# A change to a kernel

A Trainium2 kernel in raw Bass. Each change is traced through the code before it is run; then its result is given, and at the end why.

## The inputs

From the reference program:

~~~python
D_MODEL = 2048
BATCH = 1
SEQ = 256
DEPTH = 1
CHUNK = 64
M_HEADS = 4
M_QK_DIM = 128
M_V_DIM = 256
M_CONV = 4
A_HEADS = 8
A_HEAD_DIM = 128
A_PAST_CHUNKS = 8
A_MAX_REL = 128
D_FF = 5632
FFN_CONV = 3
EPS = 1e-6
NEG = -1e30
M_QK = M_HEADS * M_QK_DIM
M_V = M_HEADS * M_V_DIM
A_W = A_HEADS * A_HEAD_DIM
SPLITS = (M_QK, M_QK, M_V, M_V, M_HEADS, M_HEADS, A_W, A_W, A_W, D_MODEL, D_MODEL)
PROJ_WIDTH = sum(SPLITS)
kernel_name = "hybrid_mlstm_chunkattn_convffn"
_drawn_inputs = setup_inputs
def setup_inputs(seed: int = 0) -> dict:
    key = jax.random.key(seed)
    ks = jax.random.split(key, 24)
    f32 = jnp.float32
    def nrm(k, shape, scale):
        return jax.random.normal(k, shape, f32) * scale
    return {
        "x": nrm(ks[0], (BATCH, SEQ, D_MODEL), 1.0),
        "norm_mix": 1.0 + nrm(ks[1], (DEPTH, D_MODEL), 0.02),
        "w_in": nrm(ks[2], (DEPTH, D_MODEL, PROJ_WIDTH), D_MODEL ** -0.5),
        "conv_qk_w": nrm(ks[3], (DEPTH, M_CONV, 2 * M_QK), M_CONV ** -0.5),
        "conv_qk_b": nrm(ks[4], (DEPTH, 2 * M_QK), 0.02),
        "b_igate": nrm(ks[5], (DEPTH, M_HEADS), 0.1),
        "b_fgate": jnp.linspace(3.0, 6.0, M_HEADS, dtype=f32)[None, :] + nrm(ks[6], (DEPTH, M_HEADS), 0.1),
        "m_norm": 1.0 + nrm(ks[7], (DEPTH, M_V), 0.02),
        "rel_bias": nrm(ks[8], (DEPTH, A_HEADS, 2 * A_MAX_REL + 1), 0.5),
        "gate_bias": nrm(ks[9], (DEPTH, 2, D_MODEL), 0.02),
        "w_branch_m": nrm(ks[10], (DEPTH, M_V, D_MODEL), M_V ** -0.5),
        "w_branch_a": nrm(ks[11], (DEPTH, A_W, D_MODEL), A_W ** -0.5),
        "w_out": nrm(ks[12], (DEPTH, D_MODEL, D_MODEL), D_MODEL ** -0.5),
        "norm_ffn": 1.0 + nrm(ks[13], (DEPTH, D_MODEL), 0.02),
        "w_up": nrm(ks[14], (DEPTH, D_MODEL, 2 * D_FF), D_MODEL ** -0.5),
        "conv_ffn_w": nrm(ks[15], (DEPTH, FFN_CONV, D_FF), FFN_CONV ** -0.5),
        "conv_ffn_b": nrm(ks[16], (DEPTH, D_FF), 0.02),
        "w_down": nrm(ks[17], (DEPTH, D_FF, D_MODEL), D_FF ** -0.5),
        "norm_final": 1.0 + nrm(ks[18], (D_MODEL,), 0.02),
    }
def setup_inputs(seed=0):
    import zlib
    import numpy as np
    out = dict(_drawn_inputs(seed))
    spreads = {}
    factors = {'norm_mix': 4.713,
     'conv_qk_b': 64.0,
     'b_igate': 200.0,
     'm_norm': 22.757,
     'gate_bias': 8.0,
     'norm_ffn': 10.454,
     'conv_ffn_b': 15.061,
     'norm_final': 22.861}
    for name, (base, spread) in spreads.items():
        noise = np.random.default_rng([zlib.crc32(name.encode()), seed]).standard_normal(out[name].shape)
        drawn = base * np.exp(spread * noise) if base else spread * noise
        out[name] = __import__('jax').numpy.asarray(drawn.astype(out[name].dtype))
    for name, factor in factors.items():
        out[name] = (out[name] * factor).astype(out[name].dtype)
    return out
~~~

## The kernel

This version passes the check below. Parts that the changes do not touch are left out, as marked.

~~~python
from contextlib import ExitStack
import concourse.bass as bass
from concourse import mybir
F32 = mybir.dt.float32
F32R = mybir.dt.float32r
ALU = mybir.AluOpType
ACT = mybir.ActivationFunctionType
AX_X = mybir.AxisListType.X
P = 128
CHUNK = 64
EPS = 1e-6
BIG = 1e30
COLS = 256
TILE_K = 8
AHEAD = 2
HALF_K = TILE_K // 2
RAW_SLOTS = 4
HALF_SLOTS = 2 * AHEAD
WARM_UP = 26
class OwnSteps:
    def __init__(self, eng, sem):
        self.eng, self.sem, self.base, self.count = eng, sem, 0, 0
    def add(self, ins):
        ins.then_inc(self.sem, 1)
        self.count += 1
    def settle(self):
        self.eng.wait_ge(self.sem, self.base + self.count)
    def enter(self, i, per):
        self.loop_base, self.per = self.base + self.count, per
        self.base, self.count = self.loop_base + i * per, 0
    def leave(self, times):
        assert self.count == self.per, (self.count, self.per)
        self.base, self.count = self.loop_base + times * self.per, 0
def hybrid_block(nc, x, norm_mix, w_in, conv_qk_w, conv_qk_b, b_igate, b_fgate, m_norm, rel_bias, gate_bias,
                 w_branch_m, w_branch_a, w_out, norm_ffn, w_up, conv_ffn_w, conv_ffn_b, w_down, norm_final, out):
    _, S, D = x.shape
    D_FF = w_down.shape[1]
    M_H = b_igate.shape[1]
    M_V = m_norm.shape[1]
    M_QK = conv_qk_w.shape[2] // 2
    DK, DV = M_QK // M_H, M_V // M_H
    A_H = rel_bias.shape[1]
    A_W = w_branch_a.shape[1]
    DH = A_W // A_H
    REL = rel_bias.shape[2]
    A_MAX_REL = REL // 2
    TT = S // P
    KD, KV, KF = D // P, M_V // P, D_FF // P
# ... lines 49 to 51 left out
    at = 0
# ... lines 53 to 57 left out
    DOWN_TILES = [TILE_K] * (KF // TILE_K) + [KF % TILE_K]
    NDT = len(DOWN_TILES)
    M_IT, A_IT, G_IT, B_IT, O_IT, U_IT, D_IT = 2, A_H // 2, 2, 4, 4, D_FF // COLS, 4
# ... lines 61 to 66 left out
    LAST_TILE, LAST_GROUP = t, g
    A_GATES = 3 * A_IT
    def place(name, i):
        t0, g0, tiles, groups = seg[name]
        return t0 + i * tiles, g0 + i * groups
    tpad = nc.dram_tensor("tpad_scratch", (A_H, 3 * P), F32, kind="Internal")
    x2_dram = nc.dram_tensor("x2_scratch", (P, KD * S), F32, kind="Internal").ap()
    with ExitStack() as ctx:
        def sb(name, shape, dt=F32):
            return ctx.enter_context(nc.sbuf_tensor(name, shape, dt))
        def sem(name):
            return ctx.enter_context(nc.semaphore(name))
        def region(kib, *sets):
            made = []
            for one in sets:
                with ExitStack() as s:
                    made += [s.enter_context(nc.sbuf_tensor(n, shape, dt)) for n, shape, dt in one]
            ctx.enter_context(nc.sbuf_tensor(f"hold_{made[0].name}", [P, kib * 256], F32))
            return made
# ... lines 86 to 89 left out
        stages = region(
# ... lines 91 to 103 left out
            [("hm_values", [P, KV, 2 * S], F32), ("mo_sum", [P, 2, 2, S], F32), ("conv_in", [P, 2, S + 4], F32),
             ("hold_f", [P, hm_size - 4 * S - 2 * (S + 4)], F32),
             ("mv", [P, TT, 2 * DV], F32), ("conv_out", [P, 2, S], F32), ("mq", [P, 2, S], F32), ("mk", [P, 2, S], F32),
             ("decay", [P, 2, 3 * P], F32), ("mprobs", [P, 2, 3 * P], F32), ("inv", [P, 2, S], F32),
             ("hval", [P, 2, 2, S], F32), ("hsq", [P, 2, 2, S], F32), ("pick", [M_H, M_H, P], F32),
             ("g_row", [M_H, S], F32), ("m_row", [M_H, S], F32), ("future", [P, P], F32)],
            [("hold_g", [P, 2 * hm_size + TT * 2 * DV + 6 * S], F32), ("wif_parts", [P, KD, 2, P], F32R)],
            [("act_parts", [P, KF, 2 * S], F32R), ("u_conv_in", [P, 2, S + 2], F32), ("u_conv_out", [P, 2, S], F32),
             ("u_silu", [P, 2, S], F32)])
        named = {r.name: r for r in stages}
        hm_parts, ha_parts, gates, merged_parts = (named[n] for n in ("hm_parts", "ha_parts", "gates", "merged_parts"))
        hm_values = named["hm_values"]
        x_rows, wif_raw, wif_parts, x_again, x_stage = (named[n] for n in ("x_rows", "wif_raw", "wif_parts", "x_again", "x_stage"))
# ... lines 117 to 119 left out
        scores, probs_t, mo_sum, conv_in, mv = (named[n] for n in ("scores", "probs_t", "mo_sum", "conv_in", "mv"))
        conv_out, mq, mk, decay, mprobs = (named[n] for n in ("conv_out", "mq", "mk", "decay", "mprobs"))
        inv, hval, hsq, pick, g_row, m_row = (named[n] for n in ("inv", "hval", "hsq", "pick", "g_row", "m_row"))
        future = named["future"]
        act_parts, u_conv_in, u_conv_out, u_silu = (named[n] for n in ("act_parts", "u_conv_in", "u_conv_out", "u_silu"))
        ident = sb("ident", [P, P])
        ones = sb("ones", [P, S])
        lows = sb("lows", [P, 2, 2, S])
        sums = sb("sums", [P, 2, 2, S])
# ... lines 129 to 134 left out
        main = ctx.enter_context(nc.psum_tensor("main", [P, 2, 2, 512], F32))
        aux = ctx.enter_context(nc.psum_tensor("aux", [P, 4, 512], F32))
        def row_bank(f):
            return aux[:, f, :] if f < 4 else main[:, f // 2 - 2, f % 2, :]
# ... lines 139 to 145 left out
        hi_ready, lo_ready, half_used, low_copied, group_summed = (
            sem(n) for n in ("hi_ready", "lo_ready", "half_used", "low_copied", "group_summed"))
        pool_const, wif_hi, wif_lo, vec_t, vec_ready, rel_pad = (
            sem(n) for n in ("pool_const", "wif_hi", "wif_lo", "vec_t", "vec_ready", "rel_pad"))
# ... lines 150 to 154 left out
        first_tap, conv_done, mqk_ready, mqk_done, decay_ready, mprob_ready, mnum_done, floor_ready = (
            sem(n) for n in ("first_tap", "conv_done", "mqk_ready", "mqk_done", "decay_ready", "mprob_ready",
                            "mnum_done", "floor_ready"))
        h_ready, hsq_ready, mss_done, mrms_ready, mo_ready, hm_ready, hm_hi, hm_lo, eps_ready, inv_ready = (
            sem(n) for n in ("h_ready", "hsq_ready", "mss_done", "mrms_ready", "mo_ready", "hm_ready", "hm_hi", "hm_lo",
                            "eps_ready", "inv_ready"))
        a_scored, a_max, a_exp, a_prob, a_turned, a_copied, a_out, ha_hi, ha_lo, gate_done = (
            sem(n) for n in ("a_scored", "a_max", "a_exp", "a_prob", "a_turned", "a_copied", "a_out", "ha_hi", "ha_lo",
                            "gate_done"))
        merged_ready, merged_hi, merged_lo, xs_copied, x2_sq, h2_hi, h2_lo, acc_ready, ss_done, rms_ready, r_ready = (
            sem(n) for n in ("merged_ready", "merged_hi", "merged_lo", "xs_copied", "x2_sq", "h2_hi", "h2_lo",
                            "acc_ready", "ss_done", "rms_ready", "r_ready"))
        u_scaled, u_tap, u_conv, u_act, u_silu_done, act_hi, act_lo = (
            sem(n) for n in ("u_scaled", "u_tap", "u_conv", "u_act", "u_silu_done", "act_hi", "act_lo"))
        x3_ready, x3_sq, x3_final, fin_ss, fin_rms, fin_r, rows_turned, rows_a, rows_v = (
            sem(n) for n in ("x3_ready", "x3_sq", "x3_final", "fin_ss", "fin_rms", "fin_r", "rows_turned", "rows_a",
                            "rows_v"))
        act_own, dve_own, pool_own = sem("act_own"), sem("dve_own"), sem("pool_own")
        V_MIX, V_FFN, V_FIN, V_CW, V_CB, V_MN, V_GB = 0, 16, 32, 48, 80, 88, 96
        V_UW, V_UB = P, P + 3 * KF
        def vcol(c):
            return vec[:, bass.ds(c, 1)]
        def turn_bank(k):
            return (main[:, 1, k % 6, :] if k % 6 < 2 else aux[:, k % 6 - 2, :])[:, 0:S]
        diag = r_bc[:].rearrange("p (t q) -> p t q", t=TT)
        block = ctx.enter_context(nc.Block())
        def tile_rows(j_in_seg, name):
            return DOWN_TILES[j_in_seg % NDT] if name == "D" else TILE_K
        @block.sync
        def _(sp):
            xr = x[0].rearrange("(t p) d -> p t d", p=P)
            sp.dma_start(vec_rows[V_MIX:V_MIX + KD, 0, :], norm_mix[0].rearrange("(r p) -> r p", p=P)).then_inc(mix_in, 16)
            for k in range(2 * TT):
                tt, half = k % 2, slice(k // 2 * (D // 2), (k // 2 + 1) * (D // 2))
                sp.dma_start(x_rows[:, tt, half], xr[:, tt, half]).then_inc(x_in[k], 16)
            def load(n, j, w, k0, kn, col):
                if not (isinstance(n, int) and n < RAW_SLOTS):
                    sp.wait_ge(lo_ready, 2 * (n - RAW_SLOTS + 1))
                src = w[0, k0 * P:(k0 + kn) * P, bass.ds(col, COLS)].rearrange("(k p) c -> p k c", p=P)
                sp.dma_start(raw[:, j % RAW_SLOTS, 0:kn, :], src).then_inc(w_loaded[j % RAW_SLOTS], 16)
            def load_group(n, j, w, col, count=2):
                for k in range(count):
                    load(n + k, j + k, w, k * TILE_K, TILE_K, col)
            def load_vectors():
                for r0, ap in ((V_FFN, norm_ffn[0].rearrange("(r p) -> r p", p=P)),
                               (V_FIN, norm_final.rearrange("(r p) -> r p", p=P)),
                               (V_CW, conv_qk_w[0].rearrange("k (r p) -> (k r) p", p=P)),
                               (V_CB, conv_qk_b[0].rearrange("(r p) -> r p", p=P)), (V_MN, m_norm[0].rearrange("(r p) -> r p", p=P)),
                               (V_GB, gate_bias[0].rearrange("k (r p) -> (k r) p", p=P))):
                    sp.dma_start(vec_rows[r0:r0 + ap.shape[0], 0, :], ap).then_inc(vec_in, 16)
                cw = conv_ffn_w[0].rearrange("k (r p) -> (k r) p", p=P)
                sp.dma_start(vec_rows[0:2 * KF, 1, :], cw[0:2 * KF, :]).then_inc(vec_in, 16)
                sp.dma_start(vec_rows[0:KF, 2, :], cw[2 * KF:3 * KF, :]).then_inc(vec_in, 16)
                sp.dma_start(vec_rows[KF:2 * KF, 2, :], conv_ffn_b[0].rearrange("(r p) -> r p", p=P)).then_inc(vec_in, 16)
# ... lines 209 to 245 left out
            for f in range(8):
                tt, q = f % 2, f // 2
                sp.wait_ge(rows_a if f % 2 == 0 else rows_v, f // 2 + 1)
                sp.dma_start(outr[:, tt, q * 512:(q + 1) * 512], rows_out[:, tt, q * 512:(q + 1) * 512]).then_inc(rows_stored, 16)
            sp.wait_ge(rows_stored, 8 * 16)
        @block.gpsimd
        def _(pool):
# ... lines 253 to 255 left out
            nc.gpsimd.affine_select(out=ident[:], in_=ident[:], compare_op=ALU.not_equal, fill=1.0, base=0,
                                    pattern=[[-1, P]], channel_multiplier=1).then_inc(pool_const, 1)
            own.add(nc.gpsimd.memset(wif_raw[:], 0.0))
            own.settle()
            wi = w_in[0].rearrange("(k p) c -> p k c", p=P)
            with nc.allow_non_contiguous_dma(reason="four columns of each gate"):
                pool.dma_start(wif_raw[:, :, 0:M_H], wi[:, :, offset["mi"]:offset["mi"] + M_H]).then_inc(wif_in, 16)
                pool.dma_start(wif_raw[:, :, 32:32 + M_H], wi[:, :, offset["mf"]:offset["mf"] + M_H]).then_inc(wif_in, 16)
                pool.dma_start(if_bias[0:M_H, 0:1], b_igate.rearrange("a h -> h a")).then_inc(wif_in, 16)
                pool.dma_start(if_bias[32:32 + M_H, 0:1], b_fgate.rearrange("a h -> h a")).then_inc(wif_in, 16)
            pool.dma_start(rel_rows[:, 0:REL], rel_bias[0]).then_inc(rel_in, 16)
            for buf, value in ((future, 0.0), (pick, 0.0), (ones, 1.0)):
                own.add(nc.gpsimd.memset(buf[:], value))
            own.settle()
            nc.gpsimd.affine_select(out=future[:], in_=future[:], compare_op=ALU.is_ge, fill=BIG, base=0,
                                    pattern=[[1, P]], channel_multiplier=-1).then_inc(pool_const, 1)
            nc.gpsimd.affine_select(out=pick[:], in_=pick[:], compare_op=ALU.not_equal, fill=1.0, base=0,
                                    pattern=[[-1, M_H], [0, P]], channel_multiplier=1).then_inc(pool_const, 1)
            pool.wait_ge(rel_pad, 1)
            pool.dma_start(tpad.ap(), rel_rows[:]).then_inc(tpad_out, 16)
            pool.wait_ge(tpad_out, 16)
            pool.wait_ge(x_turned, KD)
            pool.wait_ge(wif_lo, 1)
            for b in range(2):
                src = bass.AP(tensor=tpad, offset=1 + P * b, ap=[[1, P], [3 * P, A_H], [1, P]])
                pool.dma_start(hankel[:, :, b, :], src).then_inc(hankel_in, 16)
            pool.wait_ge(hankel_in, 32)
            for part, b in ((0, 0), (1, 1), (2, 0)):
                own.add(nc.gpsimd.tensor_copy(bias_qk[:, :, part * P:(part + 1) * P], hankel[:, :, b, ::-1]))
            own.settle()
            for part in (0, 2):
                nc.gpsimd.memset(bias_qk[0:CHUNK, :, part * P + CHUNK:(part + 1) * P], -BIG).then_inc(bias_ready, 1)
            for i in range(M_IT):
                for h in range(2):
                    pool.wait_ge(inv_ready, i + 1)
                    own.add(nc.gpsimd.tensor_tensor(hval[:, h], hval[:, h], inv[:, h:h + 1, :].to_broadcast([P, 2, S]), ALU.mult))
                    own.settle()
                    pool.wait_ge(mo_ready, 2 * i + h + 1)
                    nc.gpsimd.tensor_tensor(hm_values[:, 4 * i + 2 * h:4 * i + 2 * h + 2, 0:S], hval[:, h],
                                            mo_sum[:, h], ALU.mult).then_inc(hm_ready, 1)
            for half in range(2):
                pool.wait_ge(merged_ready, (half + 1) * B_IT)
                for tt in range(TT):
                    pool.dma_start(x_again[:, half * B_IT:(half + 1) * B_IT, tt, :],
                                   x[0, tt * P:(tt + 1) * P, half * (D // 2):(half + 1) * (D // 2)].rearrange(
                                       "p (m c) -> p m c", c=COLS)).then_inc(x_again_in[half], 16)
            with pool.Fori(0, O_IT) as i:
                _, g = place("O", i)
                for c in range(2):
                    pool.wait_ge(group_summed, g + c + 1)
                    pool.dma_start(x2_dram[:, bass.ds((2 * i + c) * 2 * S, 2 * S)],
                                   sums[:, c].rearrange("p a s -> p (a s)")).then_inc(x2_stored[c], 16)
            for c in range(2):
                pool.wait_ge(x2_stored[c], O_IT * 16)
            pool.wait_ge(half_used, 2 * seg["D"][0])
            pool.dma_start(x3[:].rearrange("p k s -> p (k s)"), x2_dram).then_inc(x3_in, 16)
        @block.scalar
        def _(act):
            own = OwnSteps(act, act_own)
            A = nc.scalar.activation
            def ahead(name, i, j):
                t0, _, tiles, _ = seg[name]
                slot, kh = (j + AHEAD) % RAW_SLOTS, tile_rows(j + AHEAD, name) // 2
                act.wait_ge(w_loaded[slot], 16 * ((t0 + j + AHEAD) // RAW_SLOTS + 1) + i * (16 * tiles // RAW_SLOTS))
                for f in range(2):
                    act.wait_ge(half_used, 2 * (t0 + j) + f + 1 + i * (2 * tiles))
                    A(parts[:, (2 * j + f) % HALF_SLOTS, 0:kh, 0, :], raw[:, slot, f * kh:(f + 1) * kh, :],
                      ACT.Copy).then_inc(hi_ready, 1)
            def copy_low(name, i, c, last_j, scale=1.0):
                t0, g0, tiles, groups = seg[name]
                act.wait_ge(half_used, 2 * (t0 + last_j + 1) + i * (2 * tiles))
                A(lows[:, c % 2], main[:, c % 2, :, S:2 * S], ACT.Copy, scale=scale).then_inc(low_copied, 1)
            def summed(name, i, c):
                _, g0, _, groups = seg[name]
                act.wait_ge(group_summed, g0 + c + 1 + i * groups)
# ... lines 331 to 354 left out
            def gates_low():
                act.wait_ge(if_done, 1)
                A(if_low_sb[:], aux[0:64, 0, S:2 * S], ACT.Copy).then_inc(if_low, 1)
            def gates_log():
                act.wait_ge(z_ready, 1)
                own.add(A(abs_row[:], z_row[:], ACT.Abs))
                own.settle()
                own.add(A(log_row[:], abs_row[:], ACT.Exp, scale=-1.0))
                own.settle()
                A(log_row[:], log_row[:], ACT.Ln, bias=1.0).then_inc(log_term, 1)
            def turn_c():
                act.wait_ge(c_turned, 1)
                A(ccol, aux[:, 1, 0:TT * M_H], ACT.Copy).then_inc(c_ready, 1)
            for i in range(M_IT):
                def first_taps(which):
                    summed("M", i, which)
                    for c in range(2):
                        ch = M_H * which + 2 * i + c
                        A(conv_out[:, c, :], conv_in[:, c, 4:4 + S], ACT.Identity, scale=vcol(V_CW + 3 * 8 + ch),
                          bias=vcol(V_CB + ch)).then_inc(first_tap, 1)
                def conv_silu(which):
                    act.wait_ge(conv_done, 2 * i + which + 1)
                    A((mq, mk)[which][:], conv_out[:], ACT.Silu).then_inc(mqk_ready, 1)
                def decays():
                    for h in range(2):
                        act.wait_ge(mqk_done, 2 * i + h + 1)
                        hd = 2 * i + h
                        own.add(A(decay[:, h, 0:S], aux[:, 2 + h, 0:S], ACT.Exp, bias=ccol[:, hd:hd + 1], scale=-1.0))
                        A(decay[:, h, S:S + P], aux[:, 2 + h, S:S + P], ACT.Exp, bias=ccol[:, M_H + hd:M_H + hd + 1],
                          scale=-1.0).then_inc(decay_ready, 1)
# ... lines 385 to 433 left out
            def gate(name, i, c, index):
                summed(name, i, c)
                for k in range(2):
                    A(gates[:, bass.ds(2 * index + k, 1), :], sums[:, 0, k:k + 1, :], ACT.Sigmoid,
                      bias=vcol(2 * index + k + V_GB)).then_inc(gate_done, 1)
# ... lines 439 to 467 left out
            with act.Fori(0, G_IT) as i:
                for c in range(2):
                    ahead("G", i, 2 * c)
                    for k in range(2):
                        both, values = (buf[:, bass.ds(4 * i + 2 * c + k, 1), :] for buf in (hm_parts, hm_values))
                        A(both[:, :, S:2 * S], values[:, :, 0:S], ACT.Copy,
                          scale=vcol(4 * i + 2 * c + k + V_MN)).then_inc(hm_hi, 1)
                    ahead("G", i, 2 * c + 1)
                    copy_low("G", i, c, 2 * c + 1)
                    gate("G", i, c, 2 * i + c + A_GATES)
            act.wait_ge(ha_lo, A_IT)
            with act.Fori(0, B_IT) as i:
                for c in range(2):
# ... lines 481 to 484 left out
                    act.wait_ge(merged_ready, 2 * i + c + 1)
                    A(merged_parts[:, bass.ds(4 * i + 2 * c, 2), 0:S], sums[:, 0], ACT.Copy).then_inc(merged_hi, 1)
            act.wait_ge(x_again_in[0], TT * 16)
            with act.Fori(0, O_IT) as i:
                for c in range(2):
                    A(x_stage[:].rearrange("p t (o c) -> p o t c", o=1), x_again[:, bass.ds(2 * i + c, 1), :, :], ACT.Copy).then_inc(xs_copied, 1)
                    ahead("O", i, 2 * c)
                    ahead("O", i, 2 * c + 1)
                    copy_low("O", i, c, 2 * c + 1)
                    summed("O", i, c)
                    for k in range(2):
                        A(h_parts[:, bass.ds(4 * i + 2 * c + k, 1), 0:S], sums[:, c, k:k + 1, :], ACT.Copy,
                          scale=vcol(4 * i + 2 * c + k + V_FFN)).then_inc(h2_hi, 1)
                    A(squares[:], sums[:, c], ACT.Square).then_inc(x2_sq, 1)
                act.wait_ge(x_again_in[1], TT * 16)
            def up(i, first):
# ... lines 501 to 515 left out
                act.wait_ge(u_act, i + 1)
                A(act_parts[:, bass.ds(2 * i, 2), 0:S], sums[:, 1], ACT.Copy).then_inc(act_hi, 1)
            up(0, True)
            with act.Fori(1, U_IT) as i:
                up(i, False)
            def down(i, last):
                for c in range(2):
                    for k in range(NDT):
                        j = NDT * c + k
                        if not (last and j >= 2 * NDT - AHEAD):
                            ahead("D", i, j)
                    copy_low("D", i, c, NDT * (c + 1) - 1)
                    act.wait_ge(x3_ready, 2 * i + c + 1)
                    A(squares[:], x3[:, bass.ds(4 * i + 2 * c, 2), :], ACT.Square).then_inc(x3_sq, 1)
# ... lines 530 to 540 left out
        def _(dve):
            own = OwnSteps(dve, dve_own)
            V = nc.vector
            def ahead(name, i, j):
                t0, _, tiles, _ = seg[name]
                slot, kh = (j + AHEAD) % RAW_SLOTS, tile_rows(j + AHEAD, name) // 2
                for f in range(2):
                    dve.wait_ge(hi_ready, 2 * (t0 + j + AHEAD) + f + 1 + i * (2 * tiles))
                    place = parts[:, (2 * j + f) % HALF_SLOTS, 0:kh]
                    V.tensor_tensor(place[:, :, 1, :], raw[:, slot, f * kh:(f + 1) * kh, :],
                                    place[:, :, 0, :].bitcast(F32), ALU.subtract).then_inc(lo_ready, 1)
            def add_group(name, i, c, dst, scale=1.0):
                _, g0, _, groups = seg[name]
                dve.wait_ge(low_copied, g0 + c + 1 + i * groups)
                V.scalar_tensor_tensor(dst, main[:, c % 2, :, 0:S], scale, lows[:, c % 2], ALU.mult, ALU.add).then_inc(group_summed, 1)
            def summed(name, i, c):
                _, g0, _, groups = seg[name]
                dve.wait_ge(group_summed, g0 + c + 1 + i * groups)
# ... lines 559 to 582 left out
            def gate_rows():
                dve.wait_ge(if_low, 1)
                own.add(V.tensor_tensor(if_sum[:], aux[0:64, 0, 0:S], if_low_sb[:], ALU.add))
                own.settle()
                own.add(V.tensor_scalar(li_row[:], if_sum[0:M_H, :], if_bias[0:M_H, 0:1], None, ALU.add))
                V.tensor_scalar(z_row[:], if_sum[32:32 + M_H, :], if_bias[32:32 + M_H, 0:1], None, ALU.add).then_inc(z_ready, 1)
            def running_rows():
                dve.wait_ge(log_term, 1)
                own.add(V.scalar_tensor_tensor(z_row[:], z_row[:], 0.0, log_row[:], ALU.min, ALU.subtract))
                own.settle()
                dve.wait_ge(pool_const, 3)
                own.add(V.tensor_tensor_scan(abs_row[:], ones[0:M_H, :], z_row[:], 0.0, ALU.mult, ALU.add))
                own.settle()
                V.tensor_tensor(li_row[:], li_row[:], abs_row[:], ALU.subtract).then_inc(c_row_ready, 1)
                dve.wait_ge(c_row_ready, 1)
                own.add(V.tensor_tensor_scan(g_row[:], li_row[:], li_row[:], -3e38, ALU.max, ALU.max))
                own.settle()
                V.tensor_tensor(m_row[:], abs_row[:], g_row[:], ALU.add).then_inc(c_row_ready, 1)
            for i in range(M_IT):
                def conv(which):
                    for k, tap in enumerate((2, 1, 0)):
                        for c in range(2):
# ... lines 605 to 609 left out
                            if tap == 0 and c == 1:
                                ins.then_inc(conv_done, 1)
                            else:
                                own.add(ins)
# ... lines 614 to 626 left out
                add_group("M", i, 2, mv[:, :, 0:DV])
                ahead("M", i, 6)
                for h in range(2):
                    dve.wait_ge(decay_ready, 2 * i + h + 1)
                    V.scalar_tensor_tensor(mprobs[:, h], aux[:, h, 0:3 * P], DK ** -0.5, decay[:, h], ALU.mult,
                                           ALU.mult).then_inc(mprob_ready, 1)
                ahead("M", i, 7)
                add_group("M", i, 3, mv[:, :, DV:2 * DV])
                ahead("M", i, 8)
                for h in range(2):
                    dve.wait_ge(floor_ready, 2 * i + h + 1)
                    if i:
                        dve.wait_ge(hm_ready, M_H // 2)
                    own.add(V.scalar_tensor_tensor(inv[:, h, :], aux[:, 2 + h, 0:S], -1.0, inv[:, h, :], ALU.mult, ALU.max))
                    own.settle()
# ... lines 642 to 645 left out
                    V.tensor_tensor(hval[:, h], aux[:, h, :].rearrange("p (v s) -> p v s", v=2),
                                    inv[:, h:h + 1, :].to_broadcast([P, 2, S]), ALU.mult).then_inc(h_ready, 1)
                ahead("M", i, 9)
                if i:
                    dve.wait_ge(hm_ready, M_H // 2)
                add_group("M", i, 4, mo_sum[:, 0])
                ahead("M", i, 10)
                dve.wait_ge(mrms_ready, i + 1)
                V.reciprocal(inv[:], inv[:]).then_inc(inv_ready, 1)
                ahead("M", i, 11)
# ... lines 656 to 703 left out
            with dve.Fori(0, B_IT) as i:
                own.enter(i, 4)
                for c in range(2):
# ... lines 707 to 711 left out
                    own.settle()
                    V.tensor_tensor(sums[:, 0], sums[:, 0], sums[:, 1], ALU.add).then_inc(merged_ready, 1)
                    dve.wait_ge(merged_hi, 2 * i + c + 1)
                    dst = merged_parts[:, bass.ds(4 * i + 2 * c, 2), :]
                    V.tensor_tensor(dst[:, :, S:2 * S], sums[:, 0], dst[:, :, 0:S].bitcast(F32), ALU.subtract).then_inc(merged_lo, 1)
                    dve.wait_ge(merged_lo, 2 * i + c + 1)
            own.leave(B_IT)
            with dve.Fori(0, O_IT) as i:
                for c in range(2):
                    ahead("O", i, 2 * c)
                    ahead("O", i, 2 * c + 1)
                    add_group("O", i, c, sums[:, c])
                    for k in range(2):
                        dve.wait_ge(h2_hi, 4 * i + 2 * c + k + 1)
                        dst = h_parts[:, bass.ds(4 * i + 2 * c + k, 1), :]
                        V.scalar_tensor_tensor(dst[:, :, S:2 * S], sums[:, c, k:k + 1, :], vcol(4 * i + 2 * c + k + V_FFN),
# ... lines 728 to 736 left out
            def up(i, first):
# ... lines 738 to 745 left out
                summed("U", i, 0)
                V.tensor_tensor(u_conv_in[:, :, 2:2 + S], sums[:, 0], r_two, ALU.mult).then_inc(u_scaled, 1)
                for c in range(2):
                    dve.wait_ge(u_tap, 2 * i + c + 1)
# ... lines 750 to 805 left out
        def _(pe):
            mm = nc.tensor.matmul
            def multiply(name, i, j, moving, k0, first, last, rows_so_far=None, high=0):
                t0, g0, tiles, groups = seg[name]
                hi = slice(high, high + S)
                kh, c = tile_rows(j, name) // 2, group_of(name, j)
                for f in range(2):
                    pe.wait_ge(lo_ready, 2 * (t0 + j) + f + 1 + i * (2 * tiles))
                    if rows_so_far:
                        rows_so_far(k0 + (f + 1) * kh)
                    if f == 0 and first and not (isinstance(i, int) and g0 + c - 1 + i * groups <= 0):
                        pe.wait_ge(group_summed, g0 + c - 1 + i * groups)
                    for k in range(kh):
                        for b in range(2):
                            w = parts[:, (2 * j + f) % HALF_SLOTS, k, :, b * P:(b + 1) * P]
                            start, stop = first and f == 0 and k == 0, last and f == 1 and k == kh - 1
                            bank, move = main[:, c % 2, b, :], moving[:, k0 + f * kh + k, :]
                            if stop:
                                mm(bank[:, hi], w[:, 1, :], move[:, hi], start=False, stop=False)
                                ins = mm(bank, w[:, 0, :], move, start=start, stop=True)
                            else:
                                mm(bank, w[:, 0, :], move, start=start, stop=False)
                                ins = mm(bank[:, hi], w[:, 1, :], move[:, hi], start=False, stop=False)
                    ins.then_inc(half_used, 1)
            def multiply_rows(name, i, j, k0, first, last):
                t0, g0, tiles, groups = seg[name]
                c = group_of(name, j)
                for f in range(2):
                    pe.wait_ge(lo_ready, 2 * (t0 + j) + f + 1 + i * (2 * tiles))
                    if f == 0 and first:
                        pe.wait_ge(group_summed, g0 + c - 1 + i * groups)
                    for k in range(HALF_K):
                        kk = k0 + f * HALF_K + k
                        for b in range(TT):
                            w = parts[:, (2 * j + f) % HALF_SLOTS, k].rearrange("p a c -> p (a c)")
                            stop, bank = last and f == 1 and k == HALF_K - 1, main[:, c % 2, b, :]
                            hi, lo = (h_parts[:, kk, a * S + b * P:a * S + (b + 1) * P] for a in range(2))
                            if stop:
                                mm(bank[:, 0:COLS], lo, w[:, 0:COLS], start=False, stop=False)
                                ins = mm(bank, hi, w, start=False, stop=True)
                            else:
                                mm(bank, hi, w, start=first and f == 0 and k == 0, stop=False)
                                ins = mm(bank[:, 0:COLS], lo, w[:, 0:COLS], start=False, stop=False)
                    ins.then_inc(half_used, 1)
            def group_of(name, j):
                return j // NDT if name == "D" else j if name == "B" else j // 2
            def project(name, i, c, moving=None):
                for k in range(2):
                    if moving is None:
                        multiply_rows(name, i, 2 * c + k, k * TILE_K, k == 0, k == 1)
                    else:
                        multiply(name, i, 2 * c + k, moving, k * TILE_K, k == 0, k == 1)
# ... lines 858 to 862 left out
            def turn(ks):
                for k in ks:
                    if k == 5:
                        pe.wait_ge(vec_ready, 1)
                    if k >= 6:
                        pe.wait_ge(h_lo, k - 5)
                    for tt in range(TT):
                        ins = mm(turn_bank(k)[:, tt * P:(tt + 1) * P], x_rows[:, tt, k * P:(k + 1) * P], diag[:, tt, :],
                                 start=True, stop=True)
                    ins.then_inc(x_turned, 1)
            pe.wait_ge(diag_ready, TT)
            turn(range(0, 8))
            for i in range(M_IT):
                if i == 0:
                    def follow(ready):
                        if ready > HALF_K:
                            turn(range(ready, min(ready + HALF_K, KD)) if ready >= 2 * HALF_K else range(0))
                        pe.wait_ge(h_lo, ready)
# ... lines 881 to 900 left out
                if i == 0:
                    pe.wait_ge(c_row_ready, 2)
                    for tt in range(TT):
                        ins = nc.tensor.transpose(aux[:, 1, tt * M_H:(tt + 1) * M_H], li_row[:, tt * P:(tt + 1) * P],
                                                  ident[0:M_H, 0:M_H])
                    ins.then_inc(c_turned, 1)
                pe.wait_ge(mqk_ready, 2 * i + 2)
                if i == 0:
                    pe.wait_ge(c_ready, 1)
                    pe.wait_ge(pool_const, 3)
                for h in range(2):
                    mm(aux[:, h, 0:S], mk[:, h, 0:P], mq[:, h, :], start=True, stop=True)
                    mm(aux[:, h, S:S + P], mk[:, h, P:S], mq[:, h, P:S], start=True, stop=True)
                    hd = 2 * i + h
                    mm(aux[:, 2 + h, 0:S], pick[:, hd, :], g_row[:], start=True, stop=False)
                    mm(aux[:, 2 + h, 0:P], ident[:], future[:], start=False, stop=True)
                    mm(aux[:, 2 + h, S:S + P], pick[:, hd, :], g_row[:, P:S], start=True, stop=False)
                    mm(aux[:, 2 + h, S:S + P], ident[:], future[:], start=False, stop=True).then_inc(mqk_done, 1)
                multiply_rows("M", i, 7, TILE_K, False, True)
                multiply("M", i, 8, h_parts, 0, True, False)
                for h in range(2):
# ... lines 922 to 924 left out
                    mm(aux[:, 2 + h, S:2 * S], pick[:, 2 * i + h, :], m_row[:], start=True, stop=True)
                    pe.wait_ge(group_summed, 6 * i + 3 + h)
                    for v in range(2):
                        dst = aux[:, h, v * S:(v + 1) * S]
                        cols = slice(h * DV + v * P, h * DV + (v + 1) * P)
                        mm(dst, mv[:, 0, cols], mprobs[:, h, 0:S], start=True, stop=False)
                        ins = mm(dst[:, P:S], mv[:, 1, cols], mprobs[:, h, S:S + P], start=False, stop=True)
                    ins.then_inc(mnum_done, 1)
                multiply("M", i, 9, h_parts, TILE_K, False, True)
                multiply("M", i, 10, h_parts, 0, True, False)
                for h in range(2):
                    pe.wait_ge(hsq_ready, 2 * i + h + 1)
                    mm(aux[:, 2, h * S:(h + 1) * S], ones[:, 0:P], hsq[:, h, 0, :], start=True, stop=False)
                    ins = mm(aux[:, 2, h * S:(h + 1) * S], ones[:, 0:P], hsq[:, h, 1, :], start=False, stop=True)
                ins.then_inc(mss_done, 1)
                multiply("M", i, 11, h_parts, TILE_K, False, True)
            with pe.Fori(0, A_IT) as i:
                project("A", i, 0, h_parts)
                project("A", i, 1, h_parts)
                project("A", i, 2)
                pe.wait_ge(group_summed, seg["A"][1] + 2 + 6 * i)
                for h in range(2):
                    mm(aux[:, h, 0:P], aq[:, h, 0:P], ak[:, h, 0:P], start=True, stop=True)
# ... lines 948 to 950 left out
                for h in range(2):
                    pe.wait_ge(a_prob, 2 * i + h + 1)
                    for q in range(3):
                        ins = nc.tensor.transpose(aux[:, 2 + h, q * P:(q + 1) * P], scores[:, h, q * P:(q + 1) * P], ident[:])
                    ins.then_inc(a_turned, 1)
                multiply("A", i, 9, h_parts, TILE_K, False, True)
                multiply("A", i, 10, h_parts, 0, True, False)
                pe.wait_ge(a_copied, 2 * i + 2)
                pe.wait_ge(group_summed, seg["A"][1] + 3 + 6 * i)
                for h in range(2):
                    dst = aux[:, 0, h * S:(h + 1) * S]
                    mm(dst, av[:, 0, h * P:(h + 1) * P], probs_t[:, h, 0:S], start=True, stop=False)
                    ins = mm(dst[:, P:S], av[:, 1, h * P:(h + 1) * P], probs_t[:, h, S:S + P], start=False, stop=True)
                ins.then_inc(a_out, 1)
                multiply("A", i, 11, h_parts, TILE_K, False, True)
            with pe.Fori(0, G_IT) as i:
                for c in range(2):
                    project("G", i, c, h_parts)
            pe.wait_ge(hm_lo, KV)
            pe.wait_ge(ha_lo, A_IT)
            with pe.Fori(0, B_IT) as i:
# ... lines 972 to 976 left out
            with pe.Fori(0, O_IT) as i:
                for c in range(2):
                    if c == 0:
                        pe.wait_ge(merged_lo, B_IT)
                    multiply("O", i, 2 * c, merged_parts, 0, True, False)
                    if c == 0:
                        pe.wait_ge(merged_lo, 2 * B_IT)
                    pe.wait_ge(xs_copied, 2 * i + c + 1)
                    for b in range(2):
                        for tt in range(TT):
                            mm(main[:, c % 2, b, tt * P:(tt + 1) * P], x_stage[:, tt, b * P:(b + 1) * P], ident[:],
                               start=False, stop=False, skip_group_check=True)
                    multiply("O", i, 2 * c + 1, merged_parts, TILE_K, False, True)
            pe.wait_ge(h2_lo, KD // 2)
            multiply("U", 0, 0, h_parts, 0, True, False)
            pe.wait_ge(h2_lo, KD)
            multiply("U", 0, 1, h_parts, TILE_K, False, True)
            pe.wait_ge(acc_ready, 2 * O_IT)
            mm(aux[:, 0, 0:S], ones[:, 0:P], acc[:, 0, :], start=True, stop=False)
            mm(aux[:, 0, 0:S], ones[:, 0:P], acc[:, 1, :], start=False, stop=True).then_inc(ss_done, 1)
            project("U", 0, 1, h_parts)
            with pe.Fori(1, U_IT) as i:
# ... lines 999 to 1007 left out
            def turn_rows(f):
                tt, q = f % 2, f // 2
                for c in range(4):
                    ins = nc.tensor.transpose(row_bank(f)[:, c * P:(c + 1) * P], x3[:, 4 * q + c, tt * P:(tt + 1) * P], ident[:])
                ins.then_inc(rows_turned, 1)
# ... lines 1013 to 1024 left out
_INS = ["x", "norm_mix", "w_in", "conv_qk_w", "conv_qk_b", "b_igate", "b_fgate", "m_norm", "rel_bias", "gate_bias",
        "w_branch_m", "w_branch_a", "w_out", "norm_ffn", "w_up", "conv_ffn_w", "conv_ffn_b", "w_down", "norm_final"]
def kernel(**inputs):
# ... lines 1028 to 1033 left out
    for name in _INS:
        a = _np.ascontiguousarray(inputs[name])
        arrays[f"in_{name}_dram"] = a
        args.append(nc.dram_tensor(f"in_{name}_dram", a.shape, _mybir.dt.from_np(a.dtype), kind="ExternalInput").ap())
    shape = arrays["in_x_dram"].shape
    args.append(nc.dram_tensor("out_0_dram", shape, _mybir.dt.float32, kind="ExternalOutput").ap())
# ... lines 1040 to 1043 left out
~~~

## The check

Each version is built for the chip and then run in the instruction-level simulator with its race detector on. The run must end, and the outputs must be finite and agree with the reference within bounds. A version can fail by a data race, a semaphore race, a deadlock, NaN or inf, wrong values, a read of memory that it has not written, or a refusal by the build. The simulator fills memory that was never written with NaN and refuses most reads of bytes that still belong to an earlier tile.

## Change 1, to the kernel above

~~~diff
--- before.py
+++ after.py
@@ -106,7 +106,7 @@
              ("mv", [P, TT, 2 * DV], F32), ("conv_out", [P, 2, S], F32), ("mq", [P, 2, S], F32), ("mk", [P, 2, S], F32),
              ("decay", [P, 2, 3 * P], F32), ("mprobs", [P, 2, 3 * P], F32), ("inv", [P, 2, S], F32),
              ("hval", [P, 2, 2, S], F32), ("hsq", [P, 2, 2, S], F32), ("pick", [M_H, M_H, P], F32),
-             ("g_row", [M_H, S], F32), ("m_row", [M_H, S], F32), ("future", [P, P], F32)],
+             ("g_row", [M_H, S], F32), ("m_row", [M_H, S], F32)],
             [("hold_g", [P, 2 * hm_size + TT * 2 * DV + 6 * S], F32), ("wif_parts", [P, KD, 2, P], F32R)],
             [("act_parts", [P, KF, 2 * S], F32R), ("u_conv_in", [P, 2, S + 2], F32), ("u_conv_out", [P, 2, S], F32),
              ("u_silu", [P, 2, S], F32)])
@@ -120,7 +120,6 @@
         scores, probs_t, mo_sum, conv_in, mv = (named[n] for n in ("scores", "probs_t", "mo_sum", "conv_in", "mv"))
         conv_out, mq, mk, decay, mprobs = (named[n] for n in ("conv_out", "mq", "mk", "decay", "mprobs"))
         inv, hval, hsq, pick, g_row, m_row = (named[n] for n in ("inv", "hval", "hsq", "pick", "g_row", "m_row"))
-        future = named["future"]
         act_parts, u_conv_in, u_conv_out, u_silu = (named[n] for n in ("act_parts", "u_conv_in", "u_conv_out", "u_silu"))
         ident = sb("ident", [P, P])
         ones = sb("ones", [P, S])
@@ -155,9 +154,9 @@
         first_tap, conv_done, mqk_ready, mqk_done, decay_ready, mprob_ready, mnum_done, floor_ready = (
             sem(n) for n in ("first_tap", "conv_done", "mqk_ready", "mqk_done", "decay_ready", "mprob_ready",
                             "mnum_done", "floor_ready"))
-        h_ready, hsq_ready, mss_done, mrms_ready, mo_ready, hm_ready, hm_hi, hm_lo, eps_ready, inv_ready = (
+        h_ready, hsq_ready, mss_done, mrms_ready, mo_ready, hm_ready, hm_hi, hm_lo, eps_ready, inv_ready, decay_masked, hsq_summed = (
             sem(n) for n in ("h_ready", "hsq_ready", "mss_done", "mrms_ready", "mo_ready", "hm_ready", "hm_hi", "hm_lo",
-                            "eps_ready", "inv_ready"))
+                            "eps_ready", "inv_ready", "decay_masked", "hsq_summed"))
         a_scored, a_max, a_exp, a_prob, a_turned, a_copied, a_out, ha_hi, ha_lo, gate_done = (
             sem(n) for n in ("a_scored", "a_max", "a_exp", "a_prob", "a_turned", "a_copied", "a_out", "ha_hi", "ha_lo",
                             "gate_done"))
@@ -166,6 +165,7 @@
                             "acc_ready", "ss_done", "rms_ready", "r_ready"))
         u_scaled, u_tap, u_conv, u_act, u_silu_done, act_hi, act_lo = (
             sem(n) for n in ("u_scaled", "u_tap", "u_conv", "u_act", "u_silu_done", "act_hi", "act_lo"))
+        xt_done, x2_ready = sem("xt_done"), sem("x2_ready")
         x3_ready, x3_sq, x3_final, fin_ss, fin_rms, fin_r, rows_turned, rows_a, rows_v = (
             sem(n) for n in ("x3_ready", "x3_sq", "x3_final", "fin_ss", "fin_rms", "fin_r", "rows_turned", "rows_a",
                             "rows_v"))
@@ -264,11 +264,9 @@
                 pool.dma_start(if_bias[0:M_H, 0:1], b_igate.rearrange("a h -> h a")).then_inc(wif_in, 16)
                 pool.dma_start(if_bias[32:32 + M_H, 0:1], b_fgate.rearrange("a h -> h a")).then_inc(wif_in, 16)
             pool.dma_start(rel_rows[:, 0:REL], rel_bias[0]).then_inc(rel_in, 16)
-            for buf, value in ((future, 0.0), (pick, 0.0), (ones, 1.0)):
+            for buf, value in ((pick, 0.0), (ones, 1.0)):
                 own.add(nc.gpsimd.memset(buf[:], value))
             own.settle()
-            nc.gpsimd.affine_select(out=future[:], in_=future[:], compare_op=ALU.is_ge, fill=BIG, base=0,
-                                    pattern=[[1, P]], channel_multiplier=-1).then_inc(pool_const, 1)
             nc.gpsimd.affine_select(out=pick[:], in_=pick[:], compare_op=ALU.not_equal, fill=1.0, base=0,
                                     pattern=[[-1, M_H], [0, P]], channel_multiplier=1).then_inc(pool_const, 1)
             pool.wait_ge(rel_pad, 1)
@@ -287,6 +285,19 @@
                 nc.gpsimd.memset(bias_qk[0:CHUNK, :, part * P + CHUNK:(part + 1) * P], -BIG).then_inc(bias_ready, 1)
             for i in range(M_IT):
                 for h in range(2):
+                    pool.wait_ge(decay_ready, 2 * i + h + 1)
+                    for at in (0, S):
+                        ins = nc.gpsimd.affine_select(out=decay[:, h, at:at + P], in_=decay[:, h, at:at + P],
+                                                      compare_op=ALU.is_ge, fill=0.0, base=0, pattern=[[1, P]],
+                                                      channel_multiplier=-1)
+                        if at:
+                            ins.then_inc(decay_masked, 1)
+                        else:
+                            own.add(ins)
+                for h in range(2):
+                    pool.wait_ge(hsq_ready, 2 * i + h + 1)
+                    nc.gpsimd.tensor_tensor(hsq[:, h, 0], hsq[:, h, 0], hsq[:, h, 1], ALU.add).then_inc(hsq_summed, 1)
+                for h in range(2):
                     pool.wait_ge(inv_ready, i + 1)
                     own.add(nc.gpsimd.tensor_tensor(hval[:, h], hval[:, h], inv[:, h:h + 1, :].to_broadcast([P, 2, S]), ALU.mult))
                     own.settle()
@@ -300,9 +311,8 @@
                                    x[0, tt * P:(tt + 1) * P, half * (D // 2):(half + 1) * (D // 2)].rearrange(
                                        "p (m c) -> p m c", c=COLS)).then_inc(x_again_in[half], 16)
             with pool.Fori(0, O_IT) as i:
-                _, g = place("O", i)
-                for c in range(2):
-                    pool.wait_ge(group_summed, g + c + 1)
+                for c in range(2):
+                    pool.wait_ge(x2_ready, 2 * i + c + 1)
                     pool.dma_start(x2_dram[:, bass.ds((2 * i + c) * 2 * S, 2 * S)],
                                    sums[:, c].rearrange("p a s -> p (a s)")).then_inc(x2_stored[c], 16)
             for c in range(2):
@@ -491,7 +501,7 @@
                     ahead("O", i, 2 * c)
                     ahead("O", i, 2 * c + 1)
                     copy_low("O", i, c, 2 * c + 1)
-                    summed("O", i, c)
+                    act.wait_ge(x2_ready, 2 * i + c + 1)
                     for k in range(2):
                         A(h_parts[:, bass.ds(4 * i + 2 * c + k, 1), 0:S], sums[:, c, k:k + 1, :], ACT.Copy,
                           scale=vcol(4 * i + 2 * c + k + V_FFN)).then_inc(h2_hi, 1)
@@ -590,7 +600,7 @@
                 dve.wait_ge(log_term, 1)
                 own.add(V.scalar_tensor_tensor(z_row[:], z_row[:], 0.0, log_row[:], ALU.min, ALU.subtract))
                 own.settle()
-                dve.wait_ge(pool_const, 3)
+                dve.wait_ge(pool_const, 2)
                 own.add(V.tensor_tensor_scan(abs_row[:], ones[0:M_H, :], z_row[:], 0.0, ALU.mult, ALU.add))
                 own.settle()
                 V.tensor_tensor(li_row[:], li_row[:], abs_row[:], ALU.subtract).then_inc(c_row_ready, 1)
@@ -627,7 +637,7 @@
                 add_group("M", i, 2, mv[:, :, 0:DV])
                 ahead("M", i, 6)
                 for h in range(2):
-                    dve.wait_ge(decay_ready, 2 * i + h + 1)
+                    dve.wait_ge(decay_masked, 2 * i + h + 1)
                     V.scalar_tensor_tensor(mprobs[:, h], aux[:, h, 0:3 * P], DK ** -0.5, decay[:, h], ALU.mult,
                                            ALU.mult).then_inc(mprob_ready, 1)
                 ahead("M", i, 7)
@@ -721,6 +731,11 @@
                     ahead("O", i, 2 * c)
                     ahead("O", i, 2 * c + 1)
                     add_group("O", i, c, sums[:, c])
+                    summed("O", i, c)
+                    dve.wait_ge(xt_done, 2 * i + c + 1)
+                    V.tensor_tensor(sums[:, c], sums[:, c], aux[:, c, :].rearrange("p (k s) -> p k s", k=2),
+                                    ALU.add).then_inc(x2_ready, 1)
+                    dve.wait_ge(x2_ready, 2 * i + c + 1)
                     for k in range(2):
                         dve.wait_ge(h2_hi, 4 * i + 2 * c + k + 1)
                         dst = h_parts[:, bass.ds(4 * i + 2 * c + k, 1), :]
@@ -907,15 +922,13 @@
                 pe.wait_ge(mqk_ready, 2 * i + 2)
                 if i == 0:
                     pe.wait_ge(c_ready, 1)
-                    pe.wait_ge(pool_const, 3)
+                    pe.wait_ge(pool_const, 2)
                 for h in range(2):
                     mm(aux[:, h, 0:S], mk[:, h, 0:P], mq[:, h, :], start=True, stop=True)
                     mm(aux[:, h, S:S + P], mk[:, h, P:S], mq[:, h, P:S], start=True, stop=True)
                     hd = 2 * i + h
-                    mm(aux[:, 2 + h, 0:S], pick[:, hd, :], g_row[:], start=True, stop=False)
-                    mm(aux[:, 2 + h, 0:P], ident[:], future[:], start=False, stop=True)
-                    mm(aux[:, 2 + h, S:S + P], pick[:, hd, :], g_row[:, P:S], start=True, stop=False)
-                    mm(aux[:, 2 + h, S:S + P], ident[:], future[:], start=False, stop=True).then_inc(mqk_done, 1)
+                    mm(aux[:, 2 + h, 0:S], pick[:, hd, :], g_row[:], start=True, stop=True)
+                    mm(aux[:, 2 + h, S:S + P], pick[:, hd, :], g_row[:, P:S], start=True, stop=True).then_inc(mqk_done, 1)
                 multiply_rows("M", i, 7, TILE_K, False, True)
                 multiply("M", i, 8, h_parts, 0, True, False)
                 for h in range(2):
@@ -933,9 +946,8 @@
                 multiply("M", i, 9, h_parts, TILE_K, False, True)
                 multiply("M", i, 10, h_parts, 0, True, False)
                 for h in range(2):
-                    pe.wait_ge(hsq_ready, 2 * i + h + 1)
-                    mm(aux[:, 2, h * S:(h + 1) * S], ones[:, 0:P], hsq[:, h, 0, :], start=True, stop=False)
-                    ins = mm(aux[:, 2, h * S:(h + 1) * S], ones[:, 0:P], hsq[:, h, 1, :], start=False, stop=True)
+                    pe.wait_ge(hsq_summed, 2 * i + h + 1)
+                    ins = mm(aux[:, 2, h * S:(h + 1) * S], ones[:, 0:P], hsq[:, h, 0, :], start=True, stop=True)
                 ins.then_inc(mss_done, 1)
                 multiply("M", i, 11, h_parts, TILE_K, False, True)
             with pe.Fori(0, A_IT) as i:
@@ -981,12 +993,13 @@
                     multiply("O", i, 2 * c, merged_parts, 0, True, False)
                     if c == 0:
                         pe.wait_ge(merged_lo, 2 * B_IT)
+                    multiply("O", i, 2 * c + 1, merged_parts, TILE_K, False, True)
                     pe.wait_ge(xs_copied, 2 * i + c + 1)
                     for b in range(2):
                         for tt in range(TT):
-                            mm(main[:, c % 2, b, tt * P:(tt + 1) * P], x_stage[:, tt, b * P:(b + 1) * P], ident[:],
-                               start=False, stop=False, skip_group_check=True)
-                    multiply("O", i, 2 * c + 1, merged_parts, TILE_K, False, True)
+                            ins = nc.tensor.transpose(aux[:, c, b * S + tt * P:b * S + (tt + 1) * P],
+                                                      x_stage[:, tt, b * P:(b + 1) * P], ident[:])
+                    ins.then_inc(xt_done, 1)
             pe.wait_ge(h2_lo, KD // 2)
             multiply("U", 0, 0, h_parts, 0, True, False)
             pe.wait_ge(h2_lo, KD)
~~~

### Trace

1. The diff, in order.
- `future` leaves the stage set, the names and the Pool memset and select.
- Semaphores `decay_masked`, `hsq_summed`, `xt_done` and `x2_ready` are added.
- Pool masks `decay` in SBUF and adds the halves of `hsq`.
- Pool's and ACT's waits in O move from `group_summed` to `x2_ready`.
- `pool_const` waits go from 3 to 2 on DVE and PE. DVE's `decay_ready` wait becomes `decay_masked`.
- DVE adds `aux[:, c, :]` into `sums[:, c]`.
- PE drops the two `future` matmuls per head, takes one `hsq` matmul per head, and transposes `x_stage` into aux bank c after the O group instead of accumulating it in main.

2. Stage layout. `hold_g` skips `2*hm_size + TT*2*DV + 6*S`. After it, `decay` 768, `mprobs` 768, `inv` 512, `hval` 1024 and `hsq` 1024 floats make 4096, the size of `wif_parts` (16·2·128). `pick`, `g_row` and `m_row` lie beyond that. `future` was last, so no address moves.

3. `pool_const`. The increments are now ident 1 and pick 2. The `ones` memset is settled before pick's select, so a wait for 2 covers ident, ones and pick. Both printed waits for 3 became 2.

4. Mask geometry. `base=0, pattern=[[1, P]], channel_multiplier=-1` with `is_ge` keeps q - p >= 0 and fills 0.0 elsewhere. `future` held 0 where q >= p and BIG elsewhere, over columns 0:P and S:S+P. The same squares are masked, so the selection agrees.

5. Ordering around `decay`. Pool waits `decay_ready` 2i+h+1: 1, 2, then 3, 4. The at=0 select goes to `pool_own`, the at=S select to `decay_masked`. Does DVE's wait cover the first? The Trainium skill's GPSIMD page says each core finishes its share of N before starting N+1, and an instruction completes only when all eight cores have signalled. So completion of the second implies the first. Both touch disjoint columns, and each core reads only its own partitions. The later `own.settle()` counts the added steps. Closed.

6. Can Pool come too late? At i=0 its hankel work needs `x_turned` KD, which PE reaches in group 0, and `wif_lo`. The producer of `rel_pad` is in unseen lines. At i=1 the mask follows `hm_ready` of i=0, which needs `mo_ready` 2 from groups 4 and 5 of i=0. DVE adds those before its i=1 wait for `decay_masked` 3. No cycle appears in the printed lines.

7. `hsq`. Pool writes `hsq[:, h, 0]` from both halves, [P, 256] fp32 in SBUF, legal for Pool. PE waits `hsq_summed` 1, 2, then 3, 4. The two matmuls write columns 0:256 and 256:512 of aux bank 2, each with start and stop. The second start clears bits only and leaves the first's data. Each removed accumulation is replaced by the sum. Closed.

8. The O loop, (i, c)=(0,0). ACT copies `x_stage`, giving `xs_copied` 1, does its aheads and `copy_low`, then waits `x2_ready` 1. PE multiplies both tiles, waits `xs_copied` 1, transposes four blocks and gives `xt_done` 1. DVE waits `low_copied`, adds the group, waits `group_summed` through `summed`, waits `xt_done` 1, adds and gives `x2_ready` 1. PE does not wait on `x2_ready`, so no cycle. Last trip (3,1): all reach 8.

9. Bank reuse in aux. PE writes bank 0 at (1,0) after `xs_copied` 3. ACT issues that copy only after its wait for `x2_ready` 2, which follows DVE's reads of banks 0 and 1. At (0,1) PE writes bank 1 while bank 0 may be read, and `xs_copied` 2 follows `x2_ready` 1 anyway. The `x_stage` rewrite is ordered by the same wait through `xt_done`. Entry into O follows `ha_lo` A_IT, after the attention uses of banks 0 and 1. The later sum of squares in bank 0 waits `acc_ready` 8, after the adds.

10. Values and operands in O. The transpose puts feature block b, tokens tt, at `b*S + tt*P`, which matches `(k s)` with k=2. The add takes one SBUF and one PSUM input, 512 floats in one bank. `sums` rewrites at i+1 against the `x2_dram` DMA depend on waits in unseen lines 728 to 736; the DMA now starts after `x2_ready`, so it reads the complete sum. `lows` reuse is covered because `x2_ready` follows the DVE add.

11. What does `Exp` receive now? ACT evaluates exp(c_k - g_q) with `scale=-1.0`. Before, future keys had about 1e30 added to g, so the argument was near -1e30 and the result 0. Now the future square holds raw c_k - g_q, where c = li - cumulative log forget, and g is its running maximum up to q. For k > q nothing bounds it by 0.

12. Size of that argument with these inputs. `norm_mix` is scaled by 4.713 and `w_in` by D^-0.5, so gate pre-activations have deviation about 4.7. Head 0's forget bias is about 3. The mean of softplus(-f) is then about 0.745 + 0.114 = 0.86 per token. From q=0 to k=127 the expected rise is about 127·0.86 = 109, with a spread near 20, plus the difference of two input gates. fp32 exp overflows above 88.7. There are two squares and four heads; head 1 with bias 4 averages about 78. The large `b_igate` is constant in time and cancels in c_k - g_q. At least one corner exceeding 88.7 is very likely.

13. Does the mask rescue it? The select comes after the activation has written `decay`. A pure select replaces the inf by 0.0, so `mprobs` and the outputs could stay finite. But the inf is stored in SBUF first, by the two `Exp` activations, and is read by Pool. The check names inf in its failures, while its text demands finite outputs; whether an intermediate inf stops the run is the open point. The old BIG addition kept the activation itself finite.

14. Weighing. Ordering, banks, counts and layout close on the printed lines. The remaining fault is overflow in `decay` at i=0, head 0, before masking, driven by the scaled inputs and not by schedule. The riskiest ordered access, reuse of aux bank c in O, is closed by `act.wait_ge(x2_ready, 2 * i + c + 1)`. The forecast leans to inf on the way, with a pass if only the selected values matter.

Verdict before the run: it produces NaN or inf (chance of passing: 42 in 100).

### Result

The version produced NaN or inf.

~~~text
NonfiniteError: dt.float32@aux_set+1024:[[2048, 128], [1, 256]]_acted has 6 nonfinite elements, 0.018310546875%
~~~

## Trying a fix

Steps 11 and 12 found this fault. Offset 1024 with row step 2048 is `aux[:, 2, 0:S]`, head 0's first `Exp`; its 6 nonfinite results are 0.0183 percent of 128·256. Step 13's open point is settled: the activation result itself must be finite, so the later select is too late.

~~~diff
--- before.py
+++ after.py
@@ -390,7 +390,10 @@
                         act.wait_ge(mqk_done, 2 * i + h + 1)
                         hd = 2 * i + h
-                        own.add(A(decay[:, h, 0:S], aux[:, 2 + h, 0:S], ACT.Exp, bias=ccol[:, hd:hd + 1], scale=-1.0))
-                        A(decay[:, h, S:S + P], aux[:, 2 + h, S:S + P], ACT.Exp, bias=ccol[:, M_H + hd:M_H + hd + 1],
-                          scale=-1.0).then_inc(decay_ready, 1)
+                        own.add(A(decay[:, h, 0:S], aux[:, 2 + h, 0:S], ACT.Abs, bias=ccol[:, hd:hd + 1], scale=-1.0))
+                        own.add(A(decay[:, h, S:S + P], aux[:, 2 + h, S:S + P], ACT.Abs, bias=ccol[:, M_H + hd:M_H + hd + 1],
+                                  scale=-1.0))
+                        own.settle()
+                        own.add(A(decay[:, h, 0:S], decay[:, h, 0:S], ACT.Exp, scale=-1.0))
+                        A(decay[:, h, S:S + P], decay[:, h, S:S + P], ACT.Exp, scale=-1.0).then_inc(decay_ready, 1)
                 ahead("M", i, 0)
                 ahead("M", i, 1)
~~~

`Abs` stores |c_k - g_q|, and `Exp` of its negative is at most 1. Kept squares have c_k no greater than g_q, so their values stay; future entries are finite and Pool zeroes them. `own.settle()` orders both writes before their reads, without any new wait between engines. The added `act_own` steps enter the running count. What remains is a fault the early stop hid, perhaps in Pool's mask ordering or the O loop's unseen lines. Chance of passing: 87 in 100.

The patched version passed the check.

The run confirms that bounding the argument before `Exp` removes the overflow: the patch cures the fault, and Pool's mask and the rest of the change stay. It gives up the direct `Exp` from `aux`, for two `Abs` passes and one `own.settle()` per head. No second fault showed, though no hunk was run alone. The two activations in `decays()` are the only printed places that need it. The patched version was not run on a chip.

## Why change 1 failed

The rule comes from the message: this check tests an activation's own result, so a select that follows `decay_ready` is too late, whatever it later writes.

In the passing kernel `mm(aux[:, 2 + h, 0:P], ident[:], future[:], start=False, stop=True)` made the argument about -1e30 in the first square's future entries, and the same matmul into `aux[:, 2 + h, S:S + P]` did so in the second's. The message gives h = 0 but not the trip, so the head is 0 or 2; i = 0, and so head 0, is likely.

On a chip the harm is likely none: the select writes 0.0 over those entries before `mprobs` reads them. This is not run.

The trace in hindsight. Steps 11 and 12 decided it: no upper bound for k > q, and an expected rise near 127·0.86 = 109 for head 0. Recounting the mean gives 0.744 + 0.114 = 0.858, and 78 for head 1 also holds.

Step 13 left open whether an inf that is later masked stops the run. The result settles that. Step 12 said only that overflow was very likely, and six elements in one activation confirm it.

Step 6 relied partly on left-out lines, for the producer of `rel_pad` and the add of group 5. Step 10 left the reuse of `sums` to unseen lines. The patched version keeps Pool's mask, the `hsq` sum and the O-loop change as they were, so its pass covers steps 5 to 10 too, in the simulator only.

To carry over. When a mask moves from before an exponential to after it, bound the exponential's argument in the masked squares with the test's scaled inputs, because this check tests the activation's own result for inf.
